# A change to a kernel

A Trainium2 kernel in raw Bass. Each change is traced through the code before it is run; then its result is given, and at the end why.

## The inputs

From the reference program:

~~~python
D_MODEL = 1024
BATCH = 1
SEQ = 128
DEPTH = 2
DEC_BATCH = 1
DEC_SEQ = 512
PAST_LEN = 128
GRID_W = 64
HEAD_DIM = 64
ROPE_BASE = 10000.0
Q_BLOCK = 128
NORM_EPS = 1e-6
NEG_INF = -1e30
DA_HEADS = 4
DA_QK = 32
DA_V = 2 * DA_QK
NA_HEADS = 4
NA_WIN_R = 8
NA_WIN_C = 16
NA_QCOLS = 16
NA_KCOLS = 2 * NA_WIN_C
SW_HEADS = 4
SW_KV_HEADS = 2
SW_WINDOW = 128
SW_BLOCK = SW_WINDOW
MLA_HEADS = 4
MLA_Q_RANK = 256
MLA_KV_RANK = 128
MLA_NOPE = 64
MLA_ROPE = 32
MLA_V = 64
N_BRANCH = 4
BRANCH_WIDTH = D_MODEL // 4
N_EXPERTS = 16
EC_CAPACITY = 2
D_EXPERT = 1024
IN_SIZES = (
    DA_HEADS * 2 * DA_QK, DA_HEADS * 2 * DA_QK, DA_HEADS * DA_V,
    NA_HEADS * HEAD_DIM, NA_HEADS * HEAD_DIM, NA_HEADS * HEAD_DIM,
    SW_HEADS * HEAD_DIM, SW_KV_HEADS * HEAD_DIM, SW_KV_HEADS * HEAD_DIM,
    MLA_Q_RANK, MLA_KV_RANK, MLA_ROPE,
)
IN_DIM = sum(IN_SIZES)
kernel_name = "hybrid_diffusion_prefix_step"
~~~

The reference program's inputs, by name, type and shape:

~~~text
x_prompt: float32 [1, 128, 1024]
x_sample: float32 [1, 512, 1024]
cache_diff_k: float32 [1, 2, 128, 4, 64]
cache_diff_v: float32 [1, 2, 128, 4, 64]
cache_na_k: float32 [1, 2, 128, 4, 64]
cache_na_v: float32 [1, 2, 128, 4, 64]
cache_swa_k: float32 [1, 2, 128, 2, 64]
cache_swa_v: float32 [1, 2, 128, 2, 64]
cache_mla_ckv: float32 [1, 2, 128, 128]
cache_mla_kpe: float32 [1, 2, 128, 32]
c: float32 [1, 1024]
c_ctx: float32 [1024]
w_mod: float32 [2, 1024, 6144]
b_mod: float32 [2, 6144]
g_norm1: float32 [2, 1024]
g_norm2: float32 [2, 1024]
w_in: float32 [2, 1024, 2464]
da_lambda: float32 [2, 4, 32]
da_subln: float32 [2, 64]
na_rpb: float32 [2, 4, 15, 31]
sw_sink: float32 [2, 4]
mla_q_norm: float32 [2, 256]
mla_w_uq: float32 [2, 256, 384]
mla_kv_norm: float32 [2, 128]
mla_w_ukv: float32 [2, 128, 512]
w_gate: float32 [2, 1024, 4096]
w_branch: float32 [2, 4, 256, 1024]
w_out: float32 [2, 1024, 1024]
w_router: float32 [2, 1024, 16]
w_e_gate: float32 [2, 16, 1024, 1024]
w_e_up: float32 [2, 16, 1024, 1024]
w_e_down: float32 [2, 16, 1024, 1024]
g_final: float32 [1024]
~~~

## The kernel

This version passes the check below. Parts that the changes do not touch are left out, as marked.

~~~python
import math
from contextlib import ExitStack
import numpy as np
import concourse.bass as bass
from concourse import mybir
F32 = mybir.dt.float32
F32R = mybir.dt.float32r
U32 = mybir.dt.uint32
ALU = mybir.AluOpType
ACT = mybir.ActivationFunctionType
AX = mybir.AxisListType
D, L, P = 1024, 2, 128
NS, NP = 512, 128
T = (NS + NP) // P
TS = NS // P
KD = D // P
GRID_W, HEADS, HD, DQK = 64, 4, 64, 32
NOPE, ROPE_D = 64, 32
DM_ = NOPE + ROPE_D
QR, KVR = 256, 128
NE, DE, CAP_S, CAP_P = 16, 1024, 64, 16
CAP = CAP_S + CAP_P
EPS = 1e-6
IN_DIM = 2464
NEG = -1e30
LAM_INIT = [0.8 - 0.6 * math.exp(-0.3 * l) for l in range(L)]
NW = 512
KC = 2
NQ = KD // KC
RING = 8
HIGH = 4
# ... lines 32 to 47 stand in the diff
CH_GATE0 = 2 * NQ
LOOPED = NE // 2 - 1
CH_LAYER = CH_DENSE + NE * CH_EXP
N_CHUNKS = CH_MOD + L * CH_LAYER
W_IN = {"D": (2048, 416), "Aq": (0, 256), "Akv": (256, 512), "Bq": (768, 256), "Bkv": (1024, 512), "C": (1536, 512)}
GATES = [("D", 0), ("D", 1), ("A", 0), ("A", 1), ("B", 0), ("B", 1), ("C", 0), ("C", 1)]
BR_NO = {"A": 0, "B": 1, "C": 2, "D": 3}
STREAM = [("W", "D"), ("W", "Aq"), ("W", "Akv"), ("W", "Bq"), ("W", "Bkv"), ("G", 0), ("B", 0), ("G", 1), ("B", 1), ("W", "C"),
          ("G", 2), ("B", 2), ("G", 3), ("B", 3), ("G", 4), ("B", 4), ("G", 5), ("B", 5), ("G", 6), ("B", 6), ("G", 7), ("B", 7)]
CHUNKS_IN = {pc: 1 if pc[0] == "B" else NQ for pc in STREAM}
CHUNK0 = {pc: sum(CHUNKS_IN[x] for x in STREAM[:i]) for i, pc in enumerate(STREAM)}
CH_OUT = CH_DENSE - 2 * NQ
NEXT_W = W_IN["D"][1]
BLOCKS = [("D", 0), ("D", 1), ("D", 2), ("D", 3), ("A", 0), ("A", 1), ("B", 0), ("B", 1), ("C", 0), ("C", 1)]
def plan_units():
    units, passes = [], 0
    for bi, (br, b) in enumerate(BLOCKS):
        order = [(hh, m) for hh in range(1 if br == "D" else 2) for m in range(T)]
# ... lines 66 to 86 left out
UNITS, N_PASS = plan_units()
N_UNIT = len(UNITS)
UNIT_OF = {p: i for i, u in enumerate(UNITS) for p in u["passes"]}
FIRST_UNIT = {bi: min(i for i, u in enumerate(UNITS) if u["bi"] == bi) for bi in range(len(BLOCKS))}
# ... lines 91 to 113 left out
def segments(u):
# ... lines 115 to 118 left out
    for k0, n in runs:
        a, w = k0 * P, n * P
        while w:
            s = min(w, NW - col % NW)
# ... lines 123 to 127 left out
def plan_steps():
    at = [[[], [], []] for _ in range(N_UNIT + 2)]
    def spread(items, s0, s1):
        weight = [W_IN[pc[1]][1] if pc[0] == "W" else NW for _, pc, _, _ in items]
# ... lines 132 to 159 left out
def plan_uses():
    order = [x for name in ("D", "Aq", "Akv") for x in parts(("W", name))] + [("prep", 0, g) for g in range(4)]
    order += [x for step in AT for slot in step for x in slot] + TAIL
    use, freed, full, at, before, last, open_at = {}, {}, {}, {}, {}, [None, None], None
    n, turned = {"act": 0, "dve": 0, "full": 0}, {}
    for x in order:
# ... lines 166 to 171 left out
        if x[:3] not in use:
            r = use[x[:3]] = len(use)
            at[r] = 1 - at[r - 1] if open_at is None and r else (1 - open_at if r else 0)
            before[r], last[at[r]] = last[at[r]], r
# ... lines 176 to 207 left out
def width_of(g):
# ... lines 209 to 212 left out
                return W_IN[pc[1]][1]
    return NW
def plan_ring():
    slot, fills, free, hslot, hfree = [], [], [], [], []
    count, last, hlast = [0] * RING_E, [None] * RING_E, [None] * HIGH_E
    for g in range(N_CHUNKS):
        e = (g - CH_MOD) % CH_LAYER - CH_DENSE if g >= CH_MOD else -1
        a, h = (SLOT_E[e % RING_E], e % HIGH_E) if e >= 0 else (g % RING, g % HIGH)
        count[a] += 1
        slot.append(a)
        fills.append(count[a])
        free.append(None if last[a] is None else last[a] + 1)
        hslot.append(h)
        hfree.append(None if hlast[h] is None else hlast[h] + 1)
        last[a] = hlast[h] = g
    return slot, fills, free, hslot, hfree
SLOT, FILLS, SLOT_FREE, HSLOT, HIGH_FREE = plan_ring()
# ... lines 230 to 236 stand in the diff
            count[name] = count.get(name, 0) + 1
            slot.append(name)
            fills.append(count[name])
            free.append(None if name not in last else last[name] + 1)
            last[name] = len(slot) - 1
    return slot, fills, free, sorted(count)
LATER_SLOT, LATER_FILLS, LATER_FREE, LATER_NAMES = plan_later()
def hybrid_step(nc, x_prompt, x_sample, cache_diff_k, cache_diff_v, cache_na_k, cache_na_v, cache_swa_k,
                cache_swa_v, cache_mla_ckv, cache_mla_kpe, c, c_ctx, w_mod, b_mod, g_norm1, g_norm2, w_in,
                da_lambda, da_subln, na_rpb, sw_sink, mla_q_norm, mla_w_uq, mla_kv_norm, mla_w_ukv, w_gate,
                w_branch, w_out, w_router, w_e_gate, w_e_up, w_e_down, g_final,
                k_ident, k_rope, k_mask_na, k_mask_sw,
                y_prompt, y_sample, new_diff_k, new_diff_v, new_na_k, new_na_v, new_swa_k, new_swa_v,
                new_mla_ckv, new_mla_kpe):
    ctx = ExitStack()
    with ctx:
        def sb(name, shape, dt=F32):
# ... lines 254 to 259 left out
        rpb_dram = nc.dram_tensor("rpb_padded", (L, HEADS * 15, 127), F32, kind="Internal").ap()
# ... lines 261 to 263 left out
        sb("ring_mem", [P, RING * KC * NW])
        att_at = nc.sbuf_base
        att = sb("att", [P, 9952])
        ring = nc.alloc_sbuf_tensor_at("ring", [P, RING_E, KC, NW], F32, offset=(ring_at + 31) // 32 * 32)
        low = over("low", [P, RING_E, KC, NW], ring_at, 0)
        high_at = nc.sbuf_base
        sb("high_mem", [P, HIGH * KC * NW])
        high = over("high", [P, HIGH_E, KC, NW], high_at, 0)
        hT = [sb("hT_high", [P, KD, T * P], F32R), sb("hT_low", [P, KD, T * P], F32R)]
        U_at = nc.sbuf_base
        U = sb("U", [P, 7680])
        M = sb("M", [P, 5120])
# ... lines 276 to 281 left out
        xt1, xt2 = rows(att, 0, D), rows(U, 0, D)
# ... lines 283 to 293 left out
        qA, kvA, qB, kvB = rows(U, 0, 256), rows(U, 1280, 512), rows(U, 3840, 256), rows(U, 5120, 512)
        uC = rows(U, 1280, 512)
        ropeC_tmp = U[:, 0:384]
        gate1_b = U[:, 5120:7168].rearrange("p (g n) -> p g n", g=2)
        O_SRC = {"D": uD, "A": qA, "B": qB, "C": uC}
        w_uq = M[:, 0:768].rearrange("p (k n) -> p k n", k=2)
        w_ukv = M[:, 768:1280]
        kvn_b = M[:, 1280:1408]
        vmla = M[:, 1408:2944].rearrange("p (k n) -> p k n", k=6)
        ckvT = M[:, 2944:3712]
        cqT = M[:, 3712:4992].rearrange("p (k n) -> p k n", k=2)
        merged = rows(M, 0, D)
        gate2_b = M[:, 4096:5120]
        gfin_b = M[:, 0:1024]
# ... lines 308 to 312 left out
        gain_b, shift_b = [two(M, 1408), two(M, 0)], [two(oTr, 0), two(M, 2 * D)]
        wo_tmp = oTr[:, 2048:2560]
        ybuf = oTr[:, 0:2048].rearrange("p (b n) -> p b n", b=2)
        sig = rows(sigr, 0, NW)
# ... lines 317 to 322 left out
        xe = U[:, 0:2048].rearrange("p (b n) -> p b n", b=2)
        xeT = [over("xeT_high", [P, 2, KD, CAP], U_at, 2048), over("xeT_low", [P, 2, KD, CAP], U_at, 3328)]
        hid = U[:, 4608:5632]
        hidT = [over("hidT_high", [P, KD, CAP], U_at, 5632), over("hidT_low", [P, KD, CAP], U_at, 6272)]
        oA = sb("oA", [P, 2, P])
        sqs = sb("sqs", [P, QR])
        mask_sw = sb("mask_sw", [P, 2, P])
        mask_na = sb("mask_na", [P, GRID_W])
        rope = sb("rope", [P, TS, 192])
        ident = sb("ident", [P, P])
        qn_b = sb("qn_b", [P, QR])
        lam_b = sb("lam_b", [P, 128])
        sub_b = sb("sub_b", [P, HD])
        sink_b = sb("sink_b", [P, HEADS])
        rpad = sb("rpad", [HEADS * 15, 127])
        rraw = sb("rraw", [HEADS * 15, 31])
        cT = sb("cT", [P, 2, KD])
        csf = sb("csf", [P, KD, 2])
        csT = sb("csT", [P, KD, 4], F32R)
        modrow = U[0:5, 2048:4096].rearrange("p (b n) -> p b n", b=2)
        modsum = U[0:2, 4096:6144].rearrange("p (b n) -> p b n", b=2)
        g_row = U[0:2, 6144:7168]
# ... lines 345 to 353 stand in the diff
        s10, v10, r10 = st[:, 20:30], st[:, 30:40], st[:, 40:50]
        s20, v20, r20 = st[:, 50:70], st[:, 70:90], st[:, 90:110]
        mx, negm, sm = st[:, 110:118], st[:, 118:126], st[:, 126:134]
        rinv, cmap, es = st[:, 134:142], st[:, 142:146], st[:, 154:158]
        lam, neglam = st[:, 148:150], st[:, 150:151]
        lg = sb("lg", [P, T, NE])
        lgs = sb("lgs", [P, 2, T])
        gateT = sb("gateT", [CAP, NE])
        idxT = sb("idxT", [CAP, NE], U32)
        gate_c = sb("gate_c", [CAP, 2])
        idx_s = sb("idx_s", [CAP, 2, 2], U32)
        idx_g = sb("idx_g", [CAP, 2, 2], U32)
        ps = [ctx.enter_context(nc.psum_tensor(f"bank{i}", [P, 1024], F32)) for i in range(4)]
        def bank(i, a=0, b=NW):
            return ps[i // 2][:, NW * (i % 2) + a:NW * (i % 2) + b]
        const_in, table_in = sem("const_in"), sem("table_in")
        ring_full = [sem(f"ring_full{i}") for i in range(RING_E)]
# ... lines 371 to 375 left out
        mod_row, mod_sum = sem("mod_row"), sem("mod_sum")
        mod_out = [sem(f"mod_out{i}") for i in range(2)]
# ... lines 378 to 380 left out
        later_used, later_ev, later_out = sem("later_used"), sem("later_ev"), sem("later_out")
# ... lines 382 to 387 left out
        norm_tr, norm_high, norm_low = sem("norm_tr"), sem("norm_high"), sem("norm_low")
# ... lines 389 to 434 left out
        def later_bank(n, q):
            return bank(LATER_BANKS[n][q // 2], QW * (q % 2), QW * (q % 2 + 1))[32 * q:32 * q + 2, :]
# ... lines 437 to 444 left out
        def bank_use(r, a=0, b=NW):
# ... lines 446 to 470 left out
        def _(sp):
            sp.dma_start(ident[:, :], k_ident).then_inc(const_in, 16)
            with nc.allow_non_contiguous_dma("columns of small vectors"):
                sp.dma_start(cT[:, 0, :], c_ctx.rearrange("(k p) -> p k", p=P)).then_inc(const_in, 16)
                sp.dma_start(cT[:, 1, :], c[0].rearrange("(k p) -> p k", p=P)).then_inc(const_in, 16)
            def fill(g, src, width=NW):
                if SLOT_FREE[g] is not None:
                    sp.wait_ge(ring_used, SLOT_FREE[g])
                sp.dma_start(ring[:, SLOT[g], :, 0:width], src).then_inc(ring_full[SLOT[g]], 16)
            for g in range(CH_MOD):
                q, k = divmod(g, KD)
                l, s = FIRST[q]
# ... lines 483 to 486 left out
            def later_fill(c):
                n, k = divmod(c, KD)
                l, s = LATER[n]
                if k == 0:
                    r = b_at[n]
# ... lines 492 to 494 left out
                sp.dma_start(later_slot[LATER_SLOT[c]], w_mod[l, k * P:(k + 1) * P, s * D:(s + 1) * D]).then_inc(later_full[LATER_SLOT[c]], 16)
            for l in range(L):
                if l:
# ... lines 498 to 501 left out
                    for k in range(2):
                        later_fill(TURN_NO * KD + k)
                row = lambda a: a.rearrange("(a n) -> a n", a=1)
                def small_loads():
# ... lines 506 to 515 left out
                    for dst, src in small:
                        sp.dma_start(dst, src).then_inc(small_in, 16)
                    for dst, src in [
# ... lines 519 to 527 left out
                    ]:
                        sp.dma_start(dst, src).then_inc(small_in, 16)
# ... lines 530 to 532 left out
                def dense(w, n0, width=NW, chunks=NQ):
# ... lines 534 to 538 left out
                for kind, i in STREAM:
                    if kind == "W":
# ... lines 541 to 546 left out
                        if l and i == "D":
                            sp.wait_ge(ring_used, chunk_no(l, 0))
                            for k in range(2, KD):
                                later_fill(TURN_NO * KD + k)
                    elif kind == "G":
                        dense(w_gate[l], BR_NO[GATES[i][0]] * D + GATES[i][1] * NW)
                    else:
                        dense(w_branch[l, BR_NO[GATES[i][0]]], GATES[i][1] * NW, chunks=1)
                for j in range(2):
                    dense(w_out[l], j * NW)
                g0 = chunk_no(l, CH_DENSE)
                def matrix(w, n, g, i=None):
                    for k in range(KD):
                        src = w[l].rearrange("e (k p) n -> p e k n", p=P)[:, bass.ds(n, 1), k:k + 1, :]
# ... lines 561 to 566 left out
                        if i is None and SLOT[g + k] == 13:
                            sp.wait_ge(x_new, T * (l + 1))
                            sp.wait_ge(xn_ready, T * (2 * l + 2))
                            for j in range(4):
                                later_fill(GAP_FIRST[l] * KD + j)
# ... lines 572 to 574 left out
                        sp.dma_start(ring[:, SLOT[g + k], :, :].rearrange("p h n -> p (h n)"),
                                     src.rearrange("p e k n -> p (e k n)")).then_inc(ring_full[SLOT[g + k]], 16)
# ... lines 577 to 589 left out
                for j in range(4, GAP_PARTS[l][2]):
                    later_fill(GAP_FIRST[l] * KD + j)
# ... lines 592 to 594 left out
                last_two(LOOPED)
        @block.tensor
        def _(pe):
            mm, tr = nc.tensor.matmul, nc.tensor.transpose
            def split_done(g, i=None):
                pe.wait_ge(low_dve, g + 1 if i is None else i * (2 * CH_EXP) + (g + 1))
            def turn4(dst, src, done):
                for k in range(4):
                    ins = tr(dst(k), src(k), ident[:, :])
                ins.then_inc(done, 1)
            pe.wait_ge(const_in, 16 * N_CONST)
            pe.wait_ge(cs_ready, 4)
            pe.wait_ge(pair_ready, 2)
            def mod_rows(q):
                for k in range(KD):
                    g = KD * q + k
                    pe.wait_ge(low_dve, g + 1)
                    if k == 0 and q >= 2:
                        pe.wait_ge(mod_row, q - 1)
                    for h in range(2):
                        b = 2 * (q % 2) + h
                        if k:
                            mm(bank(b)[0:2, :], csT[:, k, 0:2], low[:, g % RING, h, :], start=False, stop=False, skip_group_check=True)
                        ins = mm(bank(b)[0:4, :], csT[:, k, :], high[:, g % HIGH, h, :], start=(k == 0), stop=(k == KD - 1))
                        if k == 0:
                            ins = mm(bank(b)[0:2, :], csT[:, k, 0:2], low[:, g % RING, h, :], start=False, stop=False, skip_group_check=True)
                    ins.then_inc(ring_used, 1)
            def mod_tail(q):
                pe.wait_ge(mod_row, q + 1)
                pe.wait_ge(bm_full[q % 2], 16 * (q // 2 + 1))
                if q >= 2:
                    pe.wait_ge(sum_ready, q - 1)
                for h in range(2):
                    ins = mm(bank(4 + 2 * (q % 2) + h)[0:2, :], pair_sum[:, :], modrow[:, q % 2, h * NW:(h + 1) * NW], start=True, stop=True)
                ins.then_inc(mod_sum, 1)
            def norm_turn(q, m, banks):
                t = T * q + m
                pe.wait_ge(xn_ready, t + 1)
                if m >= 2:
                    pe.wait_ge(norm_low, 2 * (t - 1))
                for half in range(2):
                    b = banks + 2 * (m % 2) + half
                    turn4(lambda k: bank(b, k * P, (k + 1) * P),
                          lambda k: xn[:, m % 2, (4 * half + k) * P:(4 * half + k + 1) * P], norm_tr)
            for q in range(N_FIRST):
                mod_rows(q)
                if q:
                    mod_tail(q - 1)
            norm_turn(0, 0, 0)
            mod_tail(N_FIRST - 1)
            pe.wait_ge(ones_set, 1)
            def later_bias(n):
                pe.wait_ge(later_b[n % 2], 16 * (n // 2 + 1))
                for q in range(4):
                    mm(later_bank(n, q), ones[b_at[n]:b_at[n] + 1, :], box[n][b_at[n]:b_at[n] + 1, q * QW:(q + 1) * QW],
                       start=True, stop=False)
            def later_chunks(l, a, b, n0):
                for j in range(a, b):
# ... lines 653 to 658 stand in the diff
                        ins = mm(later_bank(n, q), csf[:, k, :], later_slot[LATER_SLOT[c]][:, q * QW:(q + 1) * QW],
                                 start=False, stop=(k == KD - 1))
                    ins.then_inc(later_used, 1)
            for l in range(L):
                q1, q2 = 2 * l, 2 * l + 1
                if l:
                    later_bias(TURN_NO)
                    later_chunks(l, 0, KD, TURN_NO)
                    pe.wait_ge(y_ready, NE * l + 1)
                    pe.wait_ge(xe_ready, 2 * NE * l)
                def bank_free(r):
                    if BEFORE[r] is not None:
                        by, n = FREED[BEFORE[r]]
                        if by == "act":
                            pe.wait_ge(tile_act, N_USE["act"] * l + n)
                        else:
                            pe.wait_ge(tile_dve, N_USE["dve"] * l + n)
# ... lines 676 to 711 left out
                def qm(m):
# ... lines 713 to 715 left out
                    for k in range(2):
                        ins = mm(bank(4 + 2 * (m % 2), 0, HEADS * DM_), cqT[:, k, m * P:(m + 1) * P], w_uq[:, k, :], start=(k == 0), stop=(k == 1))
# ... lines 718 to 720 left out
                for m in range(T):
                    if l and m == 0:
                        pe.wait_ge(later_ev, TURN_NO + 1)
                    if m < T - 1:
                        norm_turn(q1, m + 1, 0)
                    if l == 0 and m == 0:
                        pe.wait_ge(sum_ready, N_FIRST)
# ... lines 728 to 740 left out
                for kb in range(6):
                    ins = mm(bank(kb // 2, 256 * (kb % 2), 256 * (kb % 2) + 256), ckvT[:, kb * P:(kb + 1) * P],
# ... lines 743 to 745 left out
                def prep(bi, g):
# ... lines 747 to 764 left out
                    elif br == "D":
                        a, e = (0, 512) if g == 2 else (512, 768)
                        ins = mm(bank_use(r, 0, e - a)[0:NOPE, :], w_ukv[:, 128 * b:128 * b + NOPE], ckvT[:, a:e], start=True, stop=True)
# ... lines 768 to 771 left out
                def scores(ui):
# ... lines 773 to 784 left out
                    for i, (col, a, w) in enumerate(runs):
                        for (r0, rn), p in maps:
                            ins = mm(ps[p % 2][:, col:col + w], qT[r0:r0 + rn, b, un["m"] * P:(un["m"] + 1) * P],
# ... lines 788 to 790 left out
                def turn(ui):
# ... lines 792 to 798 left out
                    for i in range(len(un["kb"])):
                        dst = bank(4, i * P, (i + 1) * P) if i < 4 else bank(6, 0, P)
                        ins = tr(dst, prob[:, un["passes"][0] % 4, i * P:(i + 1) * P], ident[:, :])
                    ins.then_inc(t_full, 1)
                def values(gi):
                    group = GROUPS[gi]
                    last, kbs = group[-1], UNITS[group[0]]["kb"]
                    pe.wait_ge(t_act, N_UNIT * l + last + 1)
                    pe.wait_ge(t_dve, TAIL_BEFORE[N_UNIT] * l + TAIL_BEFORE[last + 1])
                    if gi:
                        pe.wait_ge(o_ev, N_GROUP * l + gi)
                    for i, kb in enumerate(kbs):
                        for z, v in enumerate(group):
                            un, pT = UNITS[v], probT[:, P_SLOT[v], i * P:(i + 1) * P]
                            ins = mm(bank(6, P, 2 * P)[HD * z:HD * (z + 1), :], v_src(un, kb), pT, start=(i == 0), stop=(i == len(kbs) - 1))
# ... lines 814 to 899 left out
                part = GAP_PARTS[l]
                later_bias(GAP_FIRST[l])
# ... lines 902 to 905 left out
                later_chunks(l, part[0], part[1], GAP_FIRST[l])
# ... lines 907 to 916 left out
                later_chunks(l, part[1], part[2], GAP_FIRST[l])
# ... lines 918 to 968 left out
                pe.wait_ge(later_ev, GAP_FIRST[l] + GAP_PARTS[l][2] // KD)
# ... lines 970 to 974 left out
        def _(act):
            A = nc.scalar.activation
            called = [0]
            def split_high(g, i=None):
                if i is None:
                    act.wait_ge(ring_full[SLOT[g]], 16 * FILLS[g])
                    if HIGH_FREE[g] is not None:
                        act.wait_ge(ring_used, HIGH_FREE[g])
                else:
                    act.wait_ge(ring_full[SLOT[g]], i * (16 * LOOP_FILLS) + 16 * FILLS[g])
                    act.wait_ge(ring_used, i * (2 * CH_EXP) + HIGH_FREE[g])
                w = width_of(g)
                A(high[:, HSLOT[g], :, 0:w], ring[:, SLOT[g], :, 0:w], ACT.Copy).then_inc(high_done, 1)
            def high_part(dst, src, done):
                return A(dst, src.rearrange("p (k n) -> p k n", k=4), ACT.Copy).then_inc(done, 1)
            act.wait_ge(const_in, 16 * N_CONST)
            for g in range(2):
                A(csf[:, :, g], cT[:, g, :], ACT.Silu).then_inc(cs_ready, 1)
            act.wait_ge(cs_ready, 2)
            A(csT[:, :, 0:2], csf[:, :, :], ACT.Copy).then_inc(cs_ready, 1)
            def mod_evac(q):
                act.wait_ge(ring_used, KD * (q + 1))
                if q >= 2:
                    act.wait_ge(mod_sum, q - 1)
                for h in range(2):
                    ins = A(modrow[0:4, q % 2, h * NW:(h + 1) * NW], bank(2 * (q % 2) + h)[0:4, :], ACT.Copy)
                ins.then_inc(mod_row, 1)
            def call_table(func):
                if called[0]:
                    act.wait_ge(table_called, called[0])
                called[0] += 1
                A(spare, eps, func).then_inc(table_called, 1)
            def rms(q, m):
                t = T * q + m
                if q % 2:
                    act.wait_ge(x_new, T * (q // 2) + m + 1)
                else:
                    act.wait_ge(x_in[m], 16 * (q + 1))
                if t:
                    act.wait_ge(sd_ready, t)
                A(sq, xt_of(q)[:, m, :], ACT.Square, accum_out=ss[:, m:m + 1]).then_inc(sq_done, 1)
                act.wait_ge(sq_done, t + 1)
                A(sd[:, m:m + 1], ss[:, m:m + 1], ACT.Sqrt, bias=eps, scale=1.0 / D).then_inc(sd_ready, 1)
            def norm_highs(q, m):
                t = T * q + m
                for half in range(2):
# ... lines 1021 to 1025 left out
            for q in range(N_FIRST - 1):
                for k in range(KD):
                    split_high(KD * q + k + HIGH)
                    if q == N_FIRST - 2 and k == 0:
                        call_table(ACT.Sqrt)
                    if q == N_FIRST - 2 and k in (1, 3):
# ... lines 1032 to 1035 left out
            mod_evac(N_FIRST - 1)
# ... lines 1037 to 1039 left out
            def later_out_rows(n):
                act.wait_ge(later_used, KD * (n + 1))
                if n:
                    act.wait_ge(later_out, 16 * n)
                for q in range(4):
                    ins = A(box[n][0:2, q * QW:(q + 1) * QW], later_bank(n, q), ACT.Copy)
                ins.then_inc(later_ev, 1)
            for l in range(L):
                q1, q2 = 2 * l, 2 * l + 1
                def tile_out(pc, m):
# ... lines 1050 to 1052 left out
                    if kind == "W":
# ... lines 1054 to 1056 left out
                        A({"D": uD, "Aq": qA, "Akv": kvA, "Bq": qB, "Bkv": kvB, "C": uC}[name][:, m, :], bank_use(r, 0, w),
                          ACT.Copy).then_inc(tile_act, 1)
# ... lines 1059 to 1075 left out
                def ct_out(m):
                    act.wait_ge(ct_tr, 6 * l + m + 1)
                    b = m % 4
                    at = (m + 1) * P if m < T else 0
                    if m < T:
                        A(cqT[:, :, m * P:(m + 1) * P], bank(b, 0, 2 * P).rearrange("p (k n) -> p k n", k=2), ACT.Copy)
                    A(ckvT[:, at:at + P], bank(b, 2 * P, 3 * P), ACT.Copy)
                    for z in range(2):
                        ins = A(kT[NOPE:DM_, z, at:at + P], bank(b, 3 * P, 4 * P)[NOPE:DM_, :], ACT.Copy)
                    ins.then_inc(ct_ev, 1)
                if l:
                    call_table(ACT.Sqrt)
                    rms(q1, 0)
                    later_out_rows(TURN_NO)
                for m in range(T):
                    if m + 1 < T and (l or m):
                        rms(q1, m + 1)
                    if l or m:
                        norm_highs(q1, m)
                    if l and m == 0:
# ... lines 1096 to 1102 stand in the diff
                for m in range(T):
                    dense_tile(("W", "Aq"), m)
                    if m == 1:
                        act.wait_ge(c_var, l + 1)
                        A(r10, v10, ACT.Sqrt).then_inc(c_sd, 1)
                for m in range(T):
                    ct_out(m)
                    if m == T - 1:
                        ct_out(T)
                    dense_tile(("W", "Akv"), m)
                for z in range(3):
                    act.wait_ge(vm_full, 3 * l + z + 1)
                    A(vmla[:, 2 * z:2 * z + 2, :], bank(z).rearrange("p (k n) -> p k n", k=2), ACT.Copy).then_inc(vm_ev, 1)
                act.wait_ge(lam_z, l + 1)
                A(lam, lam, ACT.Exp).then_inc(lam_e, 1)
                def prep_out(bi, g):
                    br, b = BLOCKS[bi]
# ... lines 1120 to 1123 left out
                    if g < 2:
                        rows_n = DM_ if br == "D" else P
                        ins = A(qT[0:rows_n, z, a:e], bank_use(r, 0, n)[0:rows_n, :], ACT.Copy)
                    elif br == "C":
                        A(kT[0:64, z, a:e], bank_use(r, 0, n)[64 * b:64 * b + 64, :], ACT.Copy)
                        ins = A(kT[64:128, z, a:e], bank_use(r, 0, n)[64 * b:64 * b + 64, :], ACT.Copy)
                    else:
                        rows_n = NOPE if br == "D" else P
                        ins = A(kT[0:rows_n, z, a:e], bank_use(r, 0, n)[0:rows_n, :], ACT.Copy)
                    ins.then_inc(tile_act, 1)
                def turn_o_high(br, i):
                    ms = OT_M[i]
                    dst = oT[0][:, :, ms[0] * P:(ms[-1] + 1) * P]
                    if br == "A":
                        r = USE["oT", br, i]
                        wait_full(act, l, r)
                        A(dst, bank_use(r, 0, 2 * len(ms) * P).rearrange("p (k n) -> p k n", k=2), ACT.Copy).then_inc(ot_high, 1)
# ... lines 1141 to 1147 left out
                    A(dst.rearrange("p k (m n) -> p k m n", n=P), o_turned(br, ms), ACT.Copy).then_inc(ot_high, 1)
# ... lines 1149 to 1179 left out
                for ui in range(N_UNIT + 2):
# ... lines 1181 to 1185 left out
                    if 1 <= ui <= N_UNIT:
# ... lines 1187 to 1191 left out
                        A(probT[:, P_SLOT[v], 0:w], bank(4, 0, w), ACT.Copy).then_inc(t_act, 1)
# ... lines 1193 to 1203 left out
                A(w_r2[0][:, :, :], w_r, ACT.Copy).then_inc(wr_high, 1)
                for c in range(CH_OUT, CH_OUT + NQ):
                    split_high(chunk_no(l, c) + HIGH)
                def logits_out(m):
                    act.wait_ge(lgT_full, T * l + m + 1)
                    A(affT[:, m * P:(m + 1) * P], bank(6 + m % 2, 0, P)[0:NE, :], ACT.Copy).then_inc(lgT_ev, 1)
# ... lines 1210 to 1237 left out
                def hid_high(dst, n_exp):
                    for half in range(2):
                        act.wait_ge(hid_tr, n_exp * 2 + (half + 1))
                        high_part(dst[:, 4 * half:4 * half + 4, :], bank(6 + half, 0, 4 * CAP), hidT_high)
# ... lines 1242 to 1255 left out
                    for j in range(10 * NQ):
                        g = g0 + CH_GATE0 + j
                        if j == 2:
                            rows_high(1, n_exp * 2 + 2)
                        if j == 4 * NQ:
                            for half in range(2):
                                silu(half, n_exp + 1, i * (2 * CH_EXP) + g)
                        if j == 3 * NQ + 1:
                            hid_high(hidT[0], n_exp)
                        if j == 7 * NQ + 2:
                            hid_high(xeT[0][:, 0], n_exp + 1)
                        if j < 8 * NQ:
                            split_high(g + HIGH_E, i)
                        elif l + 1 < L and j < 8 * NQ + HIGH:
                            split_high(chunk_no(l + 1, j - 8 * NQ))
                act.wait_ge(lg_full, l + 1)
                for j in range(HIGH, HIGH_E):
# ... lines 1273 to 1280 stand in the diff
                    silu(half, NE * l, g0 + CH_GATE0)
                with act.Fori(0, LOOPED) as i:
                    expert(0, i)
                    expert(1, i)
                last_two(LOOPED)
            call_table(ACT.Sqrt)
            for m in range(T):
                rms(2 * L, m)
        @block.vector
        def _(dve):
            V = nc.vector
            steps = [0]
            def then(ins):
                steps[0] += 1
                ins.then_inc(dve_step, 1)
                dve.wait_ge(dve_step, steps[0])
            def split_low(g):
# ... lines 1298 to 1301 left out
            def low_part(dst, src, top, done):
                V.tensor_tensor(dst, src.rearrange("p (k n) -> p k n", k=4), top.bitcast(F32), ALU.subtract).then_inc(done, 1)
# ... lines 1304 to 1313 left out
                cc = cos.rearrange("p (o n) -> p o n", o=1).broadcast_to([P, heads, 4 * q])
                then(V.tensor_tensor(flat, flat, cc, ALU.mult))
                return V.tensor_tensor(flat, flat, tmp.rearrange("p (h n) -> p h n", h=heads), ALU.add)
            then(V.memset(rpad[:, :], 0.0))
            dve.wait_ge(const_in, 16 * N_CONST)
            V.memset(eps, EPS).then_inc(eps_set, 1)
            V.memset(ones[:, :], 1.0).then_inc(ones_set, 1)
            dve.sem_inc(hid_ready, BUF)
            dve.sem_inc(y_ready, 1)
            V.tensor_tensor(pair_sum[:, :], ident[0:5, 0:2], ident[0:5, 2:4], ALU.add).then_inc(pair_ready, 1)
            dve.wait_ge(pair_ready, 1)
            V.tensor_scalar(pair_sum[:, :], pair_sum[:, :], ident[0:5, 4:5], None, ALU.add).then_inc(pair_ready, 1)
            dve.wait_ge(cs_ready, 3)
            V.tensor_tensor(csT[:, :, 2:4], csf[:, :, :], csT[:, :, 0:2].bitcast(F32), ALU.subtract).then_inc(cs_ready, 1)
            def mod_copy(q):
                dve.wait_ge(mod_sum, q + 1)
                if q >= 2:
                    dve.wait_ge(mod_out[q % 2], 16 * (q // 2))
                if q in GAINS:
                    dve.wait_ge(g_row_in, 16 * (GAINS.index(q) + 1))
                for h in range(2):
                    dst, src = modsum[:, q % 2, h * NW:(h + 1) * NW], bank(4 + 2 * (q % 2) + h)[0:2, :]
                    if q in GAINS:
                        ins = V.scalar_tensor_tensor(out=dst, in0=src, scalar=1.0, in1=g_row[:, h * NW:(h + 1) * NW], op0=ALU.add, op1=ALU.mult)
                    else:
                        ins = V.tensor_copy(dst, src)
                ins.then_inc(sum_ready, 1)
            def stats(q, m, last=False):
                t = T * q + m
                xt = xt_of(q)
                dve.wait_ge(sd_ready, t + 1)
                then(V.reciprocal(rstd[:, m:m + 1], sd[:, m:m + 1]))
                if m >= 2 and not last:
                    dve.wait_ge(norm_tr, 2 * (t - 1))
                    if q % 2:
                        dve.wait_ge(xn_out[m % 2], xn_store(q // 2, m) - 16)
                if last:
                    V.scalar_tensor_tensor(out=xt[:, m, :], in0=xt[:, m, :], scalar=rstd[:, m:m + 1], in1=gfin_b,
                                           op0=ALU.mult, op1=ALU.mult).then_inc(xn_ready, 1)
                else:
                    g = 1 if m < TS else 0
                    if m in (0, TS):
                        dve.wait_ge(gain_in[1 - g], 32 * (q + 1))
# ... lines 1357 to 1367 left out
            for q in range(N_FIRST - 1):
# ... lines 1369 to 1372 left out
            for k in range(HIGH):
                split_low(CH_MOD - KD + HIGH + k)
                if k == 1:
                    mod_copy(N_FIRST - 3)
# ... lines 1377 to 1380 left out
            mod_copy(N_FIRST - 2)
            norm_lows(0, 0, 0)
            split_low(CH_MOD + 1)
            mod_copy(N_FIRST - 1)
            for g in range(CH_MOD + 2, CH_MOD + HIGH):
                split_low(g)
            for l in range(L):
# ... lines 1388 to 1426 left out
                for m in range(T):
# ... lines 1428 to 1430 left out
                    src = bank(4 + 2 * (m % 2), 0, HEADS * DM_)
                    dst = uD[:, m, 0:HEADS * DM_]
                    if m == T - 1:
                        V.tensor_copy(dst, src).then_inc(qm_ready, 1)
                        continue
                    then(V.tensor_copy(dst, src))
                    X = dst.rearrange("p (h n) -> p h n", h=HEADS)[:, :, NOPE:DM_].rearrange("p h (a j q) -> p h a j q", a=2, j=2)
# ... lines 1438 to 1486 left out
                def gate_mul(j, m):
# ... lines 1488 to 1490 left out
                    dst = merged[:, m, j % 2 * NW:(j % 2 + 1) * NW] if j < 2 else sig[:, m, :]
                    V.scalar_tensor_tensor(out=dst, in0=sig[:, m, :], scalar=1.0, in1=bank_use(r),
# ... lines 1493 to 1594 left out
                def residual(half, m, g):
                    cols = slice(half * NW, (half + 1) * NW)
# ... lines 1597 to 1634 left out
                for a, n, r0, rounds in ((0, NS, 0, CAP_S // 8), (NS, NP, CAP_S, CAP_P // 8)):
                    for r in range(rounds):
                        v8 = slice(r0 + 8 * r, r0 + 8 * r + 8)
                        src = affT[:, a:a + n]
                        then(V.max(top_v[:, v8], src))
                        then(V.max_index(top_i[:, v8], top_v[:, v8], src))
                        if r < rounds - 1:
                            then(V.match_replace(src, top_v[:, v8], src, -1.0))
# ... lines 1643 to 1657 left out
                def y_half(half, e, used, first=4):
                    dve.wait_ge(ring_used, used)
                    return V.scalar_tensor_tensor(out=ybuf[0:CAP, e, half * NW:(half + 1) * NW], in0=bank(first + half)[0:CAP, :],
                                                  scalar=gate_c[:, e:e + 1], in1=gate2_b[0:CAP, half * NW:(half + 1) * NW],
                                                  op0=ALU.mult, op1=ALU.mult)
                g0 = chunk_no(l, CH_DENSE)
                def hid_product(n_exp, used):
                    dve.wait_ge(ring_used, used)
                    for half in range(2):
                        dve.wait_ge(silu_ready, n_exp * 2 + (half + 1))
                        V.tensor_tensor(hid[0:CAP, half * NW:(half + 1) * NW], sil[0:CAP, half, :], bank(2 + half)[0:CAP, :], ALU.mult).then_inc(hid_ready, 1)
# ... lines 1669 to 1672 left out
                def hid_low(dst, top, n_exp):
                    for half in range(2):
                        ks = slice(4 * half, 4 * half + 4)
                        dve.wait_ge(hidT_high, n_exp * 2 + (half + 1))
                        low_part(dst[:, ks, :], bank(6 + half, 0, 4 * CAP), top[:, ks, :], hidT_low)
# ... lines 1678 to 1739 left out
            for m in range(T):
                dve.wait_ge(x_in[m], 16 * (2 * L + 1))
                stats(2 * L, m, last=True)
        @block.gpsimd
        def _(pool):
# ... lines 1745 to 1761 left out
            def bias_in(q):
                l, s = FIRST[q]
                if q >= 2:
                    pool.wait_ge(mod_sum, q - 1)
                pool.dma_start(modrow[4:5, q % 2, :], b_mod[l:l + 1, s * D:(s + 1) * D]).then_inc(bm_full[q % 2], 16)
            def gain_row_in(q):
                l, s = FIRST[q]
                pool.dma_start(g_row, (g_norm1, g_norm2)[s // 3][l:l + 1, :].broadcast_to([2, D])).then_inc(g_row_in, 16)
            def mod_store(q):
                l, s = FIRST[q]
                pool.wait_ge(sum_ready, q + 1)
                pool.dma_start(mod_dram[l][:, s * D:(s + 1) * D], modsum[:, q % 2, :]).then_inc(mod_out[q % 2], 16)
            def later_store(n):
                l, s = LATER[n]
                pool.wait_ge(later_ev, n + 1)
                pool.dma_start(mod_dram[l][:, s * D:(s + 1) * D], box[n][0:2, :]).then_inc(later_out, 16)
# ... lines 1778 to 1790 left out
            for l in range(L):
# ... lines 1792 to 1794 left out
                    pool.wait_ge(xe_tr, 2 * NE * l)
                for m in range(T):
                    pool.dma_start(xt1[:, m, :], tok_in(l, m)).then_inc(x_in[m], 16)
                    if l and m in (0, 3):
                        shift_row(q1, 1 if m == 0 else 0)
                if l:
                    later_store(TURN_NO)
                    pool.wait_ge(later_out, 16 * (TURN_NO + 1))
                if l == 0:
                    for q in range(N_FIRST):
                        if q + 1 < N_FIRST:
                            bias_in(q + 1)
                        mod_store(q)
                        if q in GAINS[:-1]:
                            gain_row_in(GAINS[GAINS.index(q) + 1])
                        if q == 2:
                            for b in range(2):
                                pool.wait_ge(mod_out[b], 16)
# ... lines 1813 to 1819 stand in the diff
                    return rope_tile(X, rope_at[:, t0:t0 + w], rope_at[:, t0 + w:t0 + 2 * w], tmp, heads, d4)
                def kv_store(br, pairs):
                    for dst, src in pairs:
                        pool.dma_start(dst, src).then_inc(kv_out[br], 16)
                def tile_done(pc, m):
                    pool.wait_ge(tile_act, N_USE["act"] * l + count_of("dense", pc, m))
                flat = lambda t: t[0, l].rearrange("t h n -> t (h n)")
                pool.wait_ge(cn_ready, T * (l + 1))
                pool.wait_ge(table_in, 48)
                kv_store("D", [(new_mla_ckv[0, l], uD[:, T - 1, 256:384]), (new_mla_kpe[0, l], uD[:, T - 1, 384:416])])
                for m in range(TS):
                    rope_at = rope[:, m, :]
                    tile_done(("W", "Akv"), m)
                    then(rope_rows(qA[:, m, :], 0, rtmp, 8, 8))
                    rope_rows(kvA[:, m, 0:256], 0, rtmp, 8, 8).then_inc(rope_a, 1)
                    pool.wait_ge(rope_a, TS * l + m + 1)
                tile_done(("W", "Akv"), T - 1)
                kv_store("A", [(flat(new_diff_k), kvA[:, T - 1, 0:256]), (flat(new_diff_v), kvA[:, T - 1, 256:512])])
# ... lines 1838 to 1841 left out
                def na_load(b, h):
                    for r in range(2):
                        off = ((l * HEADS + 2 * b + h) * 15 + 1 - r) * 127
                        src = bass.AP(rpb_dram.tensor, off, [[1, GRID_W], [127, 14], [1, GRID_W]])
                        pool.dma_start(na_tab[64 * r:64 * r + 64, h, :].rearrange("p (j n) -> p j n", n=GRID_W), src).then_inc(natab_in[h], 16)
# ... lines 1847 to 1852 left out
                def na_reload(h):
                    last = UNITS[FIRST_UNIT[BLOCKS.index(("B", 0))] + 2 * (TS - 1) + h]["passes"][-1]
                    pool.wait_ge(s_max, N_PASS * l + last + 1)
# ... lines 1856 to 1870 left out
                for j in range(2, N_GATE):
# ... lines 1872 to 1879 left out
                    for m in range(T):
# ... lines 1881 to 1883 left out
                        dst = merged[:, m, j % 2 * NW:(j % 2 + 1) * NW]
                        G.tensor_tensor(dst, dst, sig[:, m, :], ALU.add).then_inc(g_add, 1)
# ... lines 1886 to 1898 left out
                    pool.wait_ge(xn_out[b], xn_store(l, 4 - b))
                def gather(b, ready):
                    pool.wait_ge(idx_ready, ready)
                    pool.sem_inc(pool_held, 1)
                    pool.indirect_dma_start(out=xe[0:CAP, b, :], out_offset=None, in_=xn_dram,
                                            in_offset=bass.IndirectOffsetOnAxis(ap=idx_g[:, b, 0:1], axis=0)).then_inc(xe_in[b], 16)
                def expert(e, i, rows=True):
                    n_exp = i * 2 + (NE * l + e)
                    if rows:
                        gather(e, i * 2 + (NE * l + e + 3))
                    pool.wait_ge(y_ready, n_exp + 2)
                    pool.sem_inc(pool_held, 1)
                    pool.indirect_dma_start(out=x_dram, out_offset=bass.IndirectOffsetOnAxis(ap=idx_s[:, e, 0:1], axis=0),
                                            in_=ybuf[0:CAP, e, :], in_offset=None, compute_op=ALU.add).then_inc(y_out, 16)
                    pool.wait_ge(y_out, n_exp * 16 + 16)
                    pool.sem_inc(added, 1)
                if l == 0:
# ... lines 1916 to 1922 stand in the diff
                pool.dma_start(gate2_b[CAP_S:CAP, :], mod_dram[l, 0:1, 5 * D:6 * D].broadcast_to([CAP_P, D])).then_inc(gate2_in, 16)
                if l + 1 < L:
                    for g in (1, 0):
                        gain_row(2 * (l + 1), g)
                else:
                    pool.dma_start(gfin_b, g_final.rearrange("(a n) -> a n", a=1).broadcast_to([P, D])).then_inc(gfin_in, 16)
                with pool.Fori(0, LOOPED) as i:
                    expert(0, i)
                    expert(1, i)
                expert(0, LOOPED, rows=False)
                expert(1, LOOPED, rows=False)
            pool.wait_ge(y_out, 16 * NE * L)
            pool.wait_ge(xe_tr, 2 * NE * L)
            q = 2 * L
            for m in range(T):
                pool.dma_start(xt1[:, m, :], tok_in(L, m)).then_inc(x_in[m], 16)
            for m in range(T):
                pool.wait_ge(xn_ready, T * q + m + 1)
                dst = y_sample[0, m * P:(m + 1) * P, :] if m < TS else y_prompt[0]
                pool.dma_start(dst, xt1[:, m, :]).then_inc(y_done, 16)
# ... lines 1943 to 1985 left out
~~~

## The check

Each version is built for the chip and then run in the instruction-level simulator with its race detector on. The run must end, and the outputs must be finite and agree with the reference within bounds. A version can fail by a data race, a semaphore race, a deadlock, NaN or inf, wrong values, a read of memory that it has not written, or a refusal by the build. The simulator fills memory that was never written with NaN and refuses most reads of bytes that still belong to an earlier tile.

## Change 1, to the kernel above

~~~diff
--- before.py
+++ after.py
@@ -32,16 +32,16 @@
 RING_E = 16
 HIGH_E = 8
 SLOT_E = [8, 9, 10, 11, 12, 0, 1, 2, 3, 4, 5, 6, 7, 13, 14, 15]
-FIRST = [(0, 0), (0, 1), (0, 2), (0, 4), (0, 3), (1, 1), (0, 5), (1, 4)]
+FIRST = [(0, 0), (0, 1), (0, 2), (0, 4), (1, 1), (1, 4), (0, 3)]
 N_FIRST = len(FIRST)
 GAINS = [q for q, (_, s) in enumerate(FIRST) if s in (1, 4)]
 CH_MOD = KD * N_FIRST
-LATER = [(1, 0), (1, 3), (1, 2), (1, 5)]
+LATER = [(1, 0), (1, 3), (0, 5), (1, 2), (1, 5)]
 QW = 256
-LATER_BANKS = [(3, 5), (4, 2), (2, 3), (3, 5)]
-GAP_PARTS = {0: (0, 11, 16), 1: (0, 6, 8)}
-GAP_FIRST = {0: 0, 1: 3}
-TURN_NO = 2
+LATER_BANKS = [(3, 5), (4, 2), (3, 5), (2, 3), (3, 5)]
+GAP_PARTS = {0: (0, 11, 24), 1: (0, 6, 8)}
+GAP_FIRST = {0: 0, 1: 4}
+TURN_NO = 3
 N_GATE = 8
 CH_DENSE = 6 * NQ + (NQ + 1) * N_GATE + 2 * NQ
 CH_EXP = 6 * NQ
@@ -230,7 +230,7 @@
 LOOP_FILLS = 2 * CH_EXP // RING_E
 def plan_later():
     slot, fills, free, count = [], [], [], {}
-    for vectors, names in (((0, 1), ["U5", "U6", "M0", "M1"]), ((2,), [f"U{i}" for i in range(7)]), ((3,), ["U5", "U6", "M0", "M1"])):
+    for vectors, names in (((0, 1, 2), ["U5", "U6", "M0", "M1", "M2"]), ((3,), [f"U{i}" for i in range(7)]), ((4,), ["U5", "U6", "M0", "M1"])):
         last = {}
         for i in range(KD * len(vectors)):
             name = names[i % len(names)]
@@ -345,9 +345,9 @@
         pair_sum = sb("pair_sum", [5, 2])
         ones = sb("ones", [P, 2])
         later_slot = {f"U{i}": U[:, i * D:(i + 1) * D] for i in range(7)}
-        later_slot.update({"M0": M[:, 0:D], "M1": M[:, D:2 * D]})
+        later_slot.update({"M0": M[:, 0:D], "M1": M[:, D:2 * D], "M2": M[:, 2 * D:3 * D]})
         box = [sigr[:, 1024:2048] if n == TURN_NO else M[:, 3 * D:4 * D] for n in range(len(LATER))]
-        b_at = [96 if n == TURN_NO else 32 * (n % 2 + 1) for n in range(len(LATER))]
+        b_at = [32, 64, 96, 96, 32]
         st = sb("st", [P, 160])
         spare = st[:, 8:9]
         ss, eps, sd, rstd = st[:, 0:5], st[:, 5:6], st[:, 10:15], st[:, 15:20]
@@ -653,6 +653,8 @@
                     n, k = n0 + j // KD, j % KD
                     c = n * KD + k
                     if k == 0 and j:
+                        if j >= 2 * KD:
+                            pe.wait_ge(later_ev, n - 1)
                         later_bias(n)
                     pe.wait_ge(later_full[LATER_SLOT[c]], 16 * LATER_FILLS[c])
                     for q in range(4):
@@ -1096,7 +1098,7 @@
                         act.wait_ge(later_out, 16 * (TURN_NO + 1))
                     if l == 0 and m == 1:
                         for b in range(2):
-                            act.wait_ge(mod_out[b], 16 * (N_FIRST // 2))
+                            act.wait_ge(mod_out[b], 16 * ((N_FIRST + 1 - b) // 2))
                     if m:
                         dense_tile(("W", "D"), m - 1)
                 dense_tile(("W", "D"), T - 1)
@@ -1273,8 +1275,9 @@
                     split_high(g0 + j)
                 if l == 0:
                     later_out_rows(0)
+                    later_out_rows(1)
                 rows_high(0, 2 * NE * l)
-                later_out_rows(1 if l == 0 else GAP_FIRST[l])
+                later_out_rows(2 if l == 0 else GAP_FIRST[l])
                 for j in range(CH_GATE0):
                     split_high(g0 + j + HIGH_E)
                 for half in range(2):
@@ -1813,7 +1816,7 @@
                             for g in (1, 0):
                                 mod_in(q1, g)
                     for b in range(2):
-                        pool.wait_ge(mod_out[b], 16 * (N_FIRST // 2))
+                        pool.wait_ge(mod_out[b], 16 * ((N_FIRST + 1 - b) // 2))
                 def rope_rows(X, t0, tmp, heads, d4):
                     w = 4 * d4
                     X = X.rearrange("p (h a j q) -> p h a j q", h=heads, a=2, j=2)
@@ -1916,7 +1919,9 @@
                     later_store(0)
                 gather(0, NE * l + 1)
                 gather(1, NE * l + 2)
-                last = 1 if l == 0 else GAP_FIRST[l]
+                if l == 0:
+                    later_store(1)
+                last = 2 if l == 0 else GAP_FIRST[l]
                 later_store(last)
                 pool.wait_ge(later_out, 16 * (last + 1))
                 pool.dma_start(gate2_b[0:CAP_S, :], mod_dram[l, 1:2, 5 * D:6 * D].broadcast_to([CAP_S, D])).then_inc(gate2_in, 16)
~~~

### Trace

1. The hunks in order.
- Constants: `FIRST` goes from 8 vectors to 7 in a new order. This moves `N_FIRST`, `CH_MOD`, `GAINS` and the parity of the last prelude vector. `LATER` goes from 4 to 5. `LATER_BANKS`, `GAP_PARTS`, `GAP_FIRST` and `TURN_NO` follow.
- `plan_later`: vectors 0, 1, 2 share five slots, with M2 new.
- `later_slot` gains M2 = M columns 2048 to 3072, and `b_at` becomes a literal.
- `later_chunks` gains a wait on `later_ev`.
- ACT's `mod_out` wait is now counted per parity.
- ACT adds `later_out_rows(1)`, and the last call becomes 2.
- Pool's `mod_out` wait gets the same formula.
- Pool adds `later_store(1)`, and `last` becomes 2.

2. Chunk counts. `CH_MOD` = 8 * 7 = 56. `g % RING` with RING 8 and `g % HIGH` with HIGH 4 both restart at 0 at g = 56, as they did at 64. CH_DENSE is 24 + 40 + 8 = 72 and CH_LAYER is 72 + 384 = 456, a multiple of 8. `plan_ring` recomputes its frees from the tables, so ring rotation stays consistent.

3. Gains. s in (1, 4) gives q = 1, 3, 4, 5. Does reloading the single `g_row` for adjacent vectors collide with its reader? Pool runs `mod_store(q)`, which does `pool.wait_ge(sum_ready, q + 1)`, and only then `gain_row_in(GAINS[...+1])`. At q = 3 it waits for `sum_ready` 4, so DVE has finished reading the row for 3 before the row for 4 lands. DVE then waits for `g_row_in` 16 * 3 = 48. That wait orders it.

4. `mod_out` counts. Parity 0 holds q = 0, 2, 4, 6, four stores, and (7 + 1) // 2 = 4, so 64. Parity 1 holds q = 1, 3, 5, three stores, and 7 // 2 = 3, so 48. Both waits can be met, and only by full counts.

5. PE prelude banks. `mod_rows(q)` writes `b = 2 * (q % 2) + h`. Even q uses banks 0 and 1, odd q uses banks 2 and 3. The wait before reuse is `if k == 0 and q >= 2: pe.wait_ge(mod_row, q - 1)`.
- q = 0: banks 0, 1.
- q = 1: banks 2, 3, then `mod_tail(0)`.
- q = 3: waits for `mod_row` 2, then banks 2, 3.
- q = 6, the last: waits for `mod_row` 5, meaning vectors 0 to 4 are evacuated; banks 0, 1. Then `mod_tail(5)` waits for `mod_row` 6.
Formerly the last was q = 7, on banks 2, 3.

6. What PE issues next is `norm_turn(0, 0, 0)`. With m = 0 its banks are `b = banks + 2 * (m % 2) + half` = 0 and 1. Its waits are `pe.wait_ge(xn_ready, t + 1)` with t = 0, and nothing else, because `m >= 2` is false. Has vector 6 left banks 0 and 1 by then? Its evacuation is ACT's `mod_evac(6)`, which waits for `ring_used` 56, reads `bank(2 * (q % 2) + h)[0:4, :]` = banks 0 and 1, and raises `mod_row` to 7. The only PE wait for 7 is in `mod_tail(N_FIRST - 1)`, which is issued after `norm_turn(0, 0, 0)`.

7. Could `xn_ready` 1 imply `mod_evac(6)`? `xn_ready` comes from `stats(0, 0)` on DVE, which needs `sd_ready` 1 from ACT's `rms(0, 0)` and the gain and shift rows. ACT's main loop skips `rms` at l = 0, m = 0, so `rms(0, 0)` and `rms(0, 1)` belong to the prelude. `call_table(ACT.Sqrt)` stands at q = N_FIRST - 2, k = 0, with branches at k = 1 and 3 whose bodies are left out, all ahead of the printed `mod_evac(N_FIRST - 1)`. Pool issues the gain rows for the first norm at `if q == 2`. None of these printed sources waits for `mod_row` 7. DVE's printed order also puts `norm_lows(0, 0, 0)` before `mod_copy(N_FIRST - 1)`, so DVE cannot have learned of vector 6's evacuation through `mod_sum` 7 either.

8. Could `mod_tail(5)`, between the two, carry the order? It waits for `mod_row` 6, `bm_full[1]` 48 and `sum_ready` 4. Vector 6's evacuation is the seventh increment, so no.

9. In the former version vector 6 occupied banks 0, 1, and `mod_tail(6)`, waiting for `mod_row` 7, ran before `norm_turn(0, 0, 0)`. Vector 7 sat in banks 2, 3, which `norm_turn(0, 1, 0)` touches only after `mod_tail(7)`. The odd count removes that protection. After vector 6's last matmul PE can start transposes into banks 0, 1 while ACT is starting its read of partitions 0 to 3 in those banks. The Trainium skill's PSUM page says a TensorE write and a ScalarE read of one bank and quadrant at once raise a collision, and that the hardware does not arbitrate. If the transposes win, `modrow` also takes in xn values for (0, 3).

10. Remaining places: the later vectors. n = 2 reuses banks (3, 5) of n = 0. Its bias starts at j = 16, where the new `pe.wait_ge(later_ev, n - 1)` asks for 1, that is vector 0 evacuated. Closed. n = 1 on (4, 2) touches neither. `later_b[n % 2]` needs 32 for n = 2 and 3 and 48 for n = 4, consistent with order; the fill lines are left out.

11. M2 overlaps `shift_b[1]` (M from 2048) and `merged`. Its first fill is j = 4, issued by SP after it has waited for `x_new` T * (l + 1) and `xn_ready` T * (2 * l + 2) at ring slot 13. The norm that reads the shift is finished by then. `box` is columns 3072 to 4096, disjoint from M2, and row 96 does not meet result rows 0 and 1.

12. Deadlock over `box`? ACT's `later_out_rows(1)` waits for `later_used` 16 and `later_out` 16. PE counts 16 chunks before the new `later_ev` wait, and Pool runs `later_store(0)` before the gathers. `later_out_rows(2)` needs `later_out` 32, from `later_store(1)` after the gathers. No cycle shows in the printed lines. Pool's wait for 16 * 3 covers all three stores before gate2 loads.

13. Weighing. The later-vector plumbing and the counts hold. The parity of the last prelude vector does not: PE's transposes into banks 0 and 1 and ACT's `mod_evac(6)` read have no ordering edge. It is met in the prelude, before anything else doubtful, and depends on no unseen wait on PE, whose prelude lines are printed. Wrong modulation values could follow, but the race detector would report first. The forecast is a data race on PSUM banks 0 and 1.

Verdict before the run: it fails with a data race (chance of passing: 6 in 100).

### Result

The version failed with a data race.

~~~text
PsumBankConflict: PSUM bank conflict (core 0): Activation READ(bank0) and the earlier PE WRITE(bank0) both use PSUM bank 0, partitions 0-31, and nothing orders them: the earlier instruction is PE instruction #240 and engine Activation is only synchronized with PE instructions through #234.
Prior Instruction I-1700 :  PE Matmult out=[dt.float32@bank0_set+384:[[1024, 128], [1, 128]]] in=[dt.float32@ident_set:[[128, 128], [1, 128]], dt.float32@att_set+5504:[[9952, 128], [1, 128]]] start_tensor_calc=True stop_tensor_calc=True is_transpose=True tile_size=(128, 128) tile_position=(0, 0)  update:S[norm_tr]++1
Current Instruction I-12511 : ACT Activation wait:S[mod_sum]>=5 out=[dt.float32@U_set+2048:[[7680, 4], [1, 512]]] in=[dt.float32@bank0_set:[[1024, 4], [1, 512]], 0, 1, 0] func=ActivationFunctionType.Copy 
~~~

## Trying a fix

Steps 6 to 9 found this. PE #240, raising `norm_tr`, is `norm_turn(0, 0, 0)` in bank 0; the ACT read with `mod_sum` >= 5 is `mod_evac(6)`, synchronized only through PE #234. PE needs `mod_row` 7 before that turn.

~~~diff
--- before.py
+++ after.py
@@ -641,4 +641,5 @@
                 if q:
                     mod_tail(q - 1)
+            pe.wait_ge(mod_row, N_FIRST)
             norm_turn(0, 0, 0)
             mod_tail(N_FIRST - 1)
~~~

The wait puts both halves of the turn after ACT's reads of banks 0 and 1. `mod_evac(6)` needs `ring_used` 56 and `mod_sum` 5, both raised by PE earlier, so no cycle shows, though ACT's lines before it are partly left out. The main risk is a second fault in the later vectors: M2's fills, the bias rows or the order of `later_out_rows(1)` against the gathers. Those printed counts close, so a pass is more likely than not. Chance of passing: 77 in 100.

The patched version passed the check.

The run confirms that the missing `mod_row` order was the fault; no second fault showed. The patched version was not run on a chip. The wait cures the fault and keeps the whole change. Moving the turn behind `mod_tail(N_FIRST - 1)`, which waits for the same count, would likely do as well; no run tested it.

## Why change 1 failed

The deciding rule is the message's, and the Trainium skill's PSUM page agrees: TensorE writing while ScalarE reads one bank and quadrant collides without arbitration. Before the change, eight vectors left the last in banks 2 and 3, and `mod_tail(6)` waited for vector 6's evacuation before the transposes. A chip is exposed to wrong data, either through collision or because the transposes have replaced the vector; not run.

The trace in hindsight. The forecast before the first run was right, and steps 6 to 8 decided it. Step 7 rested in part on left-out prelude bodies for `rms(0, 0)`, and step 10 on left-out `later_b` fills.

The patched version, which keeps the five later vectors, M2 and the new counts, passed, so the doubts of steps 3, 4, 10, 11 and 12 are settled for the simulator.

To carry over. When a change alters the number of passes through a PSUM rotation, work out which banks the last passes now hold, and check that the next writer of those banks is ordered, directly or through other waits, after the evacuation of the pass that holds them, and not merely after that of an earlier pass.
